# Hybrid block of gated recurrence, spatial gating, attention and feed-forward layer

A Trainium2 kernel in Tile, and a series of changes to it. Each change is traced through the code, then its result is given.

The kernel runs one layer over 512 tokens and 1024 channels: a gated recurrence, a spatially gated MLP and a compressed-plus-causal attention are merged, projected and followed by a feed-forward part. Most weight tiles are listed once in `wlist`, loaded by `wload` in list order, split into an `F32R` high and low part, and handed to the products by `unit()`, which takes no argument. Python generators interleave the work: `run` steps the main tiles and lets a `side` generator advance at a given rate, so the order in which lines are traced depends on the yields. TensorE forms products in PSUM banks, ScalarE and VectorE evacuate and combine them, and DMA moves rows and weights. Tile orders conflicting accesses by what was traced before and gives each tile one of its tag's slots at the first write.

## The inputs

The reference program's inputs, by name, type and shape:

~~~text
x: float32 [1, 512, 1024]
g_pre_mix: float32 [1, 1024]
g_post_mix: float32 [1, 1024]
g_pre_ffn: float32 [1, 1024]
g_post_ffn: float32 [1, 1024]
w_in: float32 [1, 1024, 9776]
gmlp_ln_g: float32 [1, 1024]
gmlp_ln_b: float32 [1, 1024]
gmlp_ws: float32 [1, 4, 128, 128]
gmlp_bs: float32 [1, 4, 128]
nsa_pe_k: float32 [1, 32, 64]
nsa_pe_v: float32 [1, 32, 64]
nsa_wk1: float32 [1, 2048, 256]
nsa_wk2: float32 [1, 256, 64]
nsa_wv1: float32 [1, 2048, 256]
nsa_wv2: float32 [1, 256, 64]
rnn_conv_w: float32 [1, 4, 1024]
rnn_conv_b: float32 [1, 1024]
rnn_wa: float32 [1, 16, 64, 64]
rnn_ba: float32 [1, 1024]
rnn_wx: float32 [1, 16, 64, 64]
rnn_bx: float32 [1, 1024]
rnn_lam: float32 [1, 1024]
w_br_a: float32 [1, 1024, 1024]
w_br_b: float32 [1, 1024, 1024]
w_br_c: float32 [1, 1024, 1024]
w_o: float32 [1, 1024, 1024]
w_ffn_in: float32 [1, 1024, 5632]
w_ffn_out: float32 [1, 2816, 1024]
~~~

## The kernel

This version passes the check below. Parts that the changes do not touch are left out, as marked.

~~~python
from contextlib import ExitStack
import concourse.bass as bass
import concourse.tile as tile
from concourse import mybir
from concourse._compat import with_exitstack
import concourse._compat as _compat
def _quiet(msg, *args, **kwargs):
    pass
_compat.warn_once_per_call_stack = _quiet
_compat.log.warn_once_per_call_stack = _quiet
try:
    import concourse.bass as _b
    _b.log.warn_once_per_call_stack = _quiet
except Exception:
    pass
F32 = mybir.dt.float32
F32R = mybir.dt.float32r
I32 = mybir.dt.int32
AF = mybir.ActivationFunctionType
OP = mybir.AluOpType
PSUM = bass.MemoryType.PSUM
S = 512
D = 1024
NK = 8
G = 4
NCMP = 31
NFF = 22
EPS = 1e-6
GELU_K = 0.044715
GELU_C = 0.7978845608028654
V_PRE, V_POST, V_PREF, V_POSTF, V_LNG, V_LNB = 0, 8, 16, 24, 32, 40
V_CW, V_CB, V_BA, V_BX, V_LAM = 48, 80, 88, 96, 104
NVEC = 112
T_XR, T_U, T_CMP, T_QKV, T_MG = 0, 16, 24, 28, 40
OUT_SHAPE = (S, D)
@with_exitstack
def hybrid_block(ctx: ExitStack, tc: tile.TileContext, A, out):
    nc = tc.nc
    V, SC, GP, PE, SY = nc.vector, nc.scalar, nc.gpsimd, nc.tensor, nc.sync
    const = ctx.enter_context(tc.tile_pool(name="const", bufs=1))
    mid = ctx.enter_context(tc.tile_pool(name="mid", bufs=1))
    stage = ctx.enter_context(tc.tile_pool(name="stage", bufs=2))
    merge = ctx.enter_context(tc.tile_pool(name="merge", bufs=1))
    wts = ctx.enter_context(tc.tile_pool(name="wts", bufs=2))
    big = ctx.enter_context(tc.tile_pool(name="big", bufs=1))
    phase = [None]
    TAGS = {"h": 4, "y": 4, "m": 2}
    PHASES = ({"slab": 3, "wab": 2, "vt": 2, "xc": 1, "tg": 2}, {"q": 2, "k": 1, "v": 1, "P": 2, "yb": 2, "mask": 1, "q32": 2, "tg": 1, "pc": 1},
              {"mo": 4, "x": 2, "gb": 1, "f": 1, "fx": 1})
    BANKS = [{"mm": 6, "tr": 2}, {"mm": 2, "sc": 2, "tr": 3, "o": 1}, {"mm": 6, "tr": 2}]
    psum = [None, None, None]
    def next_banks(i):
        if psum[0]:
            psum[0].__exit__(None, None, None)
        psum[0] = tc.tile_pool(name=f"psum{i}", bufs=1, space=PSUM, reuse_waits="tile")
        psum[1:] = psum[0].__enter__(), BANKS[i]
    def next_phase(i):
        if phase[0]:
            phase[0].__exit__(None, None, None)
        phase_pool.clear()
        phase[0] = tc.tile_pool(name=f"phase{i}", bufs=1, reuse_waits="tile")
        pool = phase[0].__enter__()
        for t in PHASES[i]:
            phase_pool[t] = (pool, PHASES[i][t])
    phase_pool = {}
    cnt = [0]
    def nm(s):
        cnt[0] += 1
        return f"{s}_{cnt[0]}"
    def slab(name, dt=F32, tag="slab", shape=(4, S)):
        pool, bufs = (merge if tag == "m" else big, TAGS[tag]) if tag in TAGS else phase_pool[tag]
        return pool.tile([128, *shape], dt, tag=tag, name=nm(name), bufs=bufs)
    def row(name, dt=F32, tag="row"):
        pool, bufs = phase_pool[tag] if tag in phase_pool else (mid, 6)
        return pool.tile([128, S], dt, tag=tag, name=nm(name), bufs=bufs)
    def bank(tag):
        return psum[1].tile([128, S], F32, tag=tag, name=nm(tag), bufs=psum[2][tag])
    class Pair:
        def __init__(self, name, dt=F32, tag="slab"):
            self.t = [slab(name, dt, tag) for _ in range(2)]
        def __getitem__(self, k):
            return self.t[k // 4][:, k % 4, :]
    def f32(ap):
        return ap.bitcast(F32)
    def split(src, hi, lo, lo_eng=None):
        res["hi"] = SC.activation(hi, src, AF.Copy)
        e = lo_eng or V
        if e is GP:
            GP.tensor_sub(lo, src, f32(hi))
        else:
            res["lo"] = V.tensor_sub(lo, src, f32(hi))
    res = {}
    wlist = []
    def w_in(*tiles):
        wlist.extend((A["w_in"][t], None) for t in tiles)
    def w_branch(i, j0=0, j1=8):
        for j in range(j0, j1):
            w_in(T_MG + 8 * i + j)
            wlist.append((A["w_br"][i, j], None))
    wlist += [(A["w_v"][i], None) for i in range(8)]
    w_in(T_CMP, *range(0, 8, 2), *range(1, 8, 2), *range(8, 16, 2), *range(9, 16, 2), T_CMP + 1)
    wlist.append((A["w_gate"], "gate"))
    w_in(T_CMP + 2, T_CMP + 3)
    w_in(T_MG + 16, T_MG + 17)
    for j in range(8):
        wlist.append((A["w_br"][2, j], None))
        if j < 6:
            w_in(T_MG + 18 + j)
    w_in(*range(T_U, T_U + 8), *range(T_QKV, T_QKV + 3))
    wlist += [(A["w_vp"][0, i], None) for i in range(2)]
    FILL = (3, 2, 3, 8)
    fill = []
    for j in range(8):
        fill += [(A["w_in"][T_MG + j], None), (A["w_br"][0, j], None)]
    for g in range(G):
        wlist += fill[:FILL[g]]
        fill = fill[FILL[g]:]
        if g < G - 1:
            w_in(*range(T_QKV + 3 * g + 3, T_QKV + 3 * g + 6))
        if g == 1:
            wlist += [(A["w_vp"][1, i], None) for i in range(2)]
    w_branch(1)
    wlist += [(A["w_o"][k], t) for k, t in enumerate(["h"] * 4 + ["f"] + ["m"] * 2 + [None])]
    HEAD, LAST, LASTV = 2, 2, 2
    WAIT, STEP = (5, 6, 7), (1, 1, 2)
    wlist += [(A["w_fi"][i], None if i < 2 else "h") for i in range(2 * HEAD)]
    wstop = [len(wlist)]
    NS = 9
    NP = NFF // 2 - NS
    wlist += [(A["w_fo"][i], "y" if i < 2 else None) for i in range(NP)]
    wfirst_half = len(wlist)
    wlist += [(A["w_fo"][NFF // 2 + i], "y" if NP - LAST <= i < NP - 2 else None) for i in range(NP)]
    wready = {}
    wnext = [0]
    wfirst = []
    def wload(upto):
        while wnext[0] < min(upto, wstop[0]):
            i = wnext[0]
            ap, tag = wlist[i]
            raw = stage.tile([128, 1024], F32, tag="raw", name=nm("raw"), bufs=2)
            parts = [slice(0, 512), slice(512, 1024)] if i == 0 else [slice(0, 1024)]
            for n, p in enumerate(parts):
                res["ld"] = (SC if i == n == 0 else SY).dma_start(raw[:, p], ap[:, p])
                if i == 0:
                    x_in(n + 1)
            if tag == "gate":
                hi = lo = wts.tile([128, 1024], F32R, tag="hi", name=nm("hi"), bufs=3)
                SC.activation(hi, raw, AF.Copy)
                r, h = (t.rearrange("p (k m) -> p k m", m=128)[:, :, 64:] for t in (raw, hi))
                V.tensor_sub(h, r, f32(h))
# ... lines 151 to 156 left out
            else:
                hi = wts.tile([128, 1024], F32R, tag="hi", name=nm("hi"), bufs=3)
                lo = wts.tile([128, 1024], F32R, tag="lo", name=nm("lo"), bufs=3)
# ... lines 160 to 192 left out
    def matrix(ps, xh, xl, m=128):
        hi, lo = unit()
        yield from passes(ps, hi, lo, xh, xl, m)
    next_phase(0)
    next_banks(0)
    def const0(shape, name):
        return phase_pool["slab"][0].tile(shape, F32, name=name, bufs=1)
    xt = Pair("xt", tag="m")
    def x_in(k):
        SY.dma_start(xt[k], A["xT"][:, k, :])
# ... lines 203 to 208 left out
    warm = const.tile([128, 1], F32, name="warm")
    V.memset(warm, 0.0)
    SC.activation(warm, warm, AF.Exp)
    ident = const.tile([128, 128], F32, name="ident")
# ... lines 213 to 215 left out
    cmask = const.tile([128, 4, 32], F32, name="cmask")
# ... lines 217 to 220 left out
    seen = const.tile([128, 1], F32, name="seen")
# ... lines 222 to 224 left out
    eps = const.tile([128, 1], F32, name="eps")
    V.memset(eps, EPS)
    def rsqrt(dst, src, n, scale, eps):
        a = const.tile([128, 8], F32, tag="rs_a", name=nm("rs_a"), bufs=2)[:, :n]
        ib = const.tile([128, 8], I32, tag="rs_i", name=nm("rs_i"), bufs=2)[:, :n]
        t = const.tile([128, 8], F32, tag="rs_t", name=nm("rs_t"), bufs=2)[:, :n]
# ... lines 231 to 266 left out
    ssx = const.tile([128, 4], F32, name="ssx")
    rstd = const.tile([128, 4], F32, name="rstd")
    rmul = const.tile([128, 3, 4], F32, name="rmul")
# ... lines 270 to 272 left out
    def norm():
        for i in range(2):
            for c in range(2):
                SC.activation(xr[i][:, c, :], xr[i][:, c, :], AF.Square, accum_out=ssx[:, 2 * i + c:2 * i + c + 1])
            q = slice(2 * i, 2 * i + 2)
            rsqrt(rstd[:, q], ssx[:, q], 2, 1.0 / D, EPS)
            V.tensor_scalar(rmul[:, 0, q], rstd[:, q], GELU_K ** 0.5, None, op0=OP.mult)
            V.tensor_scalar(rmul[:, 1, q], rstd[:, q], GELU_C, None, op0=OP.mult)
            V.tensor_mul(rmul[:, 2, q], rstd[:, q], rstd[:, q])
            yield
        for _ in range(19):
            yield
        rb = bank("tr")
        with tc.issue_after(res["mm"].ins):
            spread(rb, rstd)
        SC.activation(rbs, rb, AF.Copy)
        yield
        for k in range(NK):
            t = row("h32")
            V.scalar_tensor_tensor(t, xt[k], vec[:, V_PRE + k:V_PRE + k + 1], rbs, op0=OP.mult, op1=OP.mult)
            split(t, hh[k], hl[k])
            yield
        with tc.issue_after(res["lo"].ins):
            for e in range(2):
                own = slice(64 * e, 64 * e + 64)
                for i, v in enumerate((V_BA, V_BX)):
                    V.tensor_copy(bia[64 * i:64 * i + 64, e], vec[own, v:v + 8])
            V.tensor_scalar(half[:, 1], vec[:, V_LNG:V_LNG + 8], 0.5, None, op0=OP.mult)
            V.tensor_scalar(half[:, 2], vec[:, V_LNB:V_LNB + 8], 0.5, None, op0=OP.mult)
# ... lines 302 to 304 left out
    lt = const0([128, 6, 8], "lt")
    def softplus():
        for _ in range(4):
            yield
        with tc.issue_after(res["hi"].ins):
            SC.activation(lt[:, 0], lam, AF.Abs)
        SC.activation(lt[:, 1], lt[:, 0], AF.Exp, scale=-1.0)
        yield
        V.tensor_scalar(lt[:, 2], lt[:, 1], 2.0, None, op0=OP.add)
        V.reciprocal(lt[:, 2], lt[:, 2])
        V.tensor_mul(lt[:, 2], lt[:, 2], lt[:, 1])
        V.tensor_mul(lt[:, 3], lt[:, 2], lt[:, 2])
        V.memset(lt[:, 4], 1.0 / 17)
        yield
        for c in (15, 13, 11, 9, 7, 5, 3, 1):
            V.tensor_mul(lt[:, 4], lt[:, 4], lt[:, 3])
            V.tensor_scalar(lt[:, 4], lt[:, 4], 1.0 / c, None, op0=OP.add)
            if c % 4 == 1:
                yield
        V.scalar_tensor_tensor(lt[:, 4], lt[:, 4], 2.0, lt[:, 2], op0=OP.mult, op1=OP.mult)
        V.tensor_scalar(lt[:, 5], lam, -1.0, 0.0, op0=OP.mult, op1=OP.max)
        V.tensor_add(lt[:, 5], lt[:, 5], lt[:, 4])
        V.tensor_scalar(sp4, lt[:, 5], 4.0, None, op0=OP.mult)
        V.tensor_scalar(spm8, lt[:, 5], -8.0, None, op0=OP.mult)
        yield
    def gelu2(x, dst, c=None):
        s = row("gs")
        SC.activation(s, x, AF.Square, scale=GELU_K ** 0.5 if c is None else rmul[:, 0, c:c + 1])
        V.scalar_tensor_tensor(s, s, 1.0, x, op0=OP.add, op1=OP.mult)
        SC.activation(s, s, AF.Tanh, scale=GELU_C if c is None else rmul[:, 1, c:c + 1])
        V.scalar_tensor_tensor(dst, s, 1.0, x, op0=OP.add, op1=OP.mult)
    wab = {}
    def load_wab():
        raw = slab("wabr", shape=(NK, 2, 128))
        for e in range(2):
            own = slice(64 * e, 64 * e + 64)
            for i in range(2):
                for g in range(2):
                    SY.dma_start(raw[64 * i:64 * i + 64, :, e, 64 * g:64 * g + 64], A["wab"][own, g, :, own])
        hi = slab("wabh", F32R, "wab", (NK, 2, 128))
        lo = slab("wabl", F32R, "wab", (NK, 2, 128))
        wab["hi"], wab["lo"] = hi, lo
        for _ in range(4):
            yield
        for k in range(0, NK, 2):
            split(raw[:, k:k + 2], hi[:, k:k + 2], lo[:, k:k + 2])
            yield
    yc = {}
    rec = {}
    def xr_tile(b, c):
        if c == 0:
            rec[b] = dict(R=slab("r", tag="y"), GG=slab("gg", tag="m"), TI=slab("ti"))
        k = 4 * b + c
        ps = bank("mm")
        yield from matrix(ps, hh, hl)
        xc = row("xc")
        def cw(w):
            return vec[:, V_CW + 8 * w + k:V_CW + 8 * w + k + 1]
        SC.activation(xc, ps, AF.Identity, scale=cw(3), bias=vec[:, V_CB + k:V_CB + k + 1])
        for i in (1, 2, 3):
            V.scalar_tensor_tensor(xc[:, i:], ps[:, :S - i], cw(3 - i), xc[:, i:], op0=OP.mult, op1=OP.add)
        yield
        X = [row("x0", F32R), row("x1", F32R)]
        for e in range(2):
            own, other = slice(64 * e, 64 * e + 64), slice(64 - 64 * e, 128 - 64 * e)
            SC.activation(X[e][own], xc[own], AF.Copy)
            V.tensor_sub(X[e][other], xc[own], f32(X[e][own]))
        yield 6
        r, ti = rec[b]["R"][:, c, :], rec[b]["TI"][:, c, :]
        for e in range(2):
            own = slice(64 * e, 64 * e + 64)
            s = row("s", tag="tg")
            pg = bank("tr")
            with tc.issue_after(res["mm"].ins):
                for t, w in enumerate(("hi", "lo")):
                    PE.matmul(pg, wab[w][:, k, e, :], X[e], start=(t == 0), stop=(t == 1))
            SC.activation(s, pg, AF.Sigmoid, bias=bia[:, e, k:k + 1])
            SC.dma_start(ti[own], s[64:])
            SC.dma_start(r[own], s[:64])
            yield
        yield
        V.tensor_mul(ti, ti, xc)
        rec[b]["gates"] = c + 1
        yield
    def rec_batch(b):
        while rec.get(b, {}).get("gates", 0) < 2:
            yield
        r = rec[b]
        r["T"] = slab("t", tag="y" if b else "slab")
        for c in range(4):
            while r["gates"] < min(c + 2, 4):
                yield
            if c == 3:
                yield
                yield
            k = 4 * b + c
            SC.activation(r["T"][:, c, :], r["R"][:, c, :], AF.Tanh, scale=sp4[:, k:k + 1])
        root = SC.activation(r["T"], r["T"], AF.Sqrt, scale=0.25)
        with tc.issue_after(root.ins):
            for c in range(4):
                a = r["R"][:, c, :]
                SC.activation(a, a, AF.Exp, scale=spm8[:, 4 * b + c:4 * b + c + 1])
        yield
    def rec_scan(b):
        r = rec[b]
        for c in range(4):
            k = 4 * b + c
            a, t, ti = (r[n][:, c, :] for n in ("R", "T", "TI"))
            V.scalar_tensor_tensor(t, a, 1.0, t, op0=OP.add, op1=OP.mult)
            V.tensor_mul(t, t, ti)
            yield
            V.tensor_tensor_scan(ti, a, t, 0.0, op0=OP.mult, op1=OP.add)
            yield
    def rg_tile(b, c):
        ps = bank("mm")
        yield from matrix(ps, hh, hl)
        gelu2(ps, rec[b]["GG"][:, c, :])
        rec[b]["gelu"] = c + 1
    def rec_out(b):
        yc["h", b], yc["l", b] = slab("ych", F32R, "y"), slab("ycl", F32R, "y")
        for c in range(4):
            while rec[b].get("gelu", 0) <= c:
                yield
            y = row("yc32")
            V.tensor_mul(y, rec[b]["TI"][:, c, :], rec[b]["GG"][:, c, :])
            split(y, yc["h", b][:, c, :], yc["l", b][:, c, :])
            yield
    gm = {}
    def gmlp_prep():
        gw = slab("gw", tag="wab", shape=(3, S)).rearrange("p i (g t) -> p i g t", g=G)
        wsT, rwb = gm["ws"], gm["rwb"] = gw[:, 0], gw[:, 1:3]
        GP.dma_start(wsT, A["wsT"])
# ... lines 437 to 446 left out
    def v_half(f):
        if f == 0:
            gm["v"] = [slab("vt", tag="vt", shape=(2, D)) for _ in range(2)]
        b = [bank("mm") for _ in range(4)]
        def product(c, i, kk, t, hi, lo):
            k = 2 * i + kk
            x, w = ((gh, hi), (gl, hi), (gh, lo))[t]
            res["mm"] = PE.matmul(b[c], x[k][:, c * 128:(c + 1) * 128], w[:, kk * 512:kk * 512 + 512],
                                  start=(k == 0 and t == 0), stop=(k == NK - 1 and t == 2))
        for i in range(4 - LASTV):
            hi, lo = unit()
            if f == 0:
                for kk in range(2):
                    for t in range(3):
                        for c in range(4):
                            product(c, i, kk, t, hi, lo)
                        yield
                continue
            for c in range(4):
                for kk in range(2):
                    for t in range(3):
                        product(c, i, kk, t, hi, lo)
                yield
        us = [unit() for _ in range(LASTV)]
        for c in range(4):
            for i in range(LASTV):
                for kk in range(2):
                    for t in range(3):
                        product(c, 4 - LASTV + i, kk, t, *us[i])
                yield
            gelu2(b[c], gm["v"][c // 2][:, c % 2, f * 512:f * 512 + 512], c)
    def v_norm():
        st = const0([128, 4, 2, 6], "bnst")
        ag = const.tile([128, 4, 2], F32, name="bnag")
        sd = const.tile([128, 2, 4], F32, name="bnsd")
# ... lines 482 to 495 left out
    sums = tc.dram_tile([NS, 2, 128, 2, 512], F32, name="sums")
    def sums_prep(first):
        r = {}
        for _ in range(first):
            yield
        for s in range(NS + 1):
            if s:
                x = r[s - 1]
                with tc.issue_after(res["lo"].ins):
                    V.tensor_sub(x[:, 1, 0], x[:, 1, 1], x[:, 1, 0])
                V.tensor_add(x[:, 0, 0], x[:, 0, 0], x[:, 1, 0])
                V.tensor_tensor(x[:, :, 1], x[:, :, 1], x[:, 0:1, 0].to_broadcast([128, 2, 512]), op=OP.subtract)
                for i in range(2):
                    SY.dma_start(sums[s - 1, i], x[:, :, i])
            if s < NS:
                x = r[s] = slab("fo", shape=(2, 2, 512))
                for n in range(2):
                    with tc.issue_after(res["ld"].ins):
                        SY.dma_start(x[:, n].rearrange("p a n -> p (a n)"), A["w_fo"][n * (NFF // 2) + NFF // 2 - NS + s])
            yield
            yield
    ya = {}
    def u_tile(j):
# ... lines 519 to 530 left out
        cb = mid.tile([128, 1, 128], F32, tag="cb", name=nm("cb"), bufs=2)
# ... lines 532 to 541 left out
    gates = const.tile([128, 4, 64], F32, name="gates")
    kcb = const.tile([128, G, 64], F32, name="kcb")
    vch = const.tile([128, S], F32R, name="vch")
    vcl = const.tile([128, S], F32R, name="vcl")
    GP.memset(kcb, 0.0)
    comp = {}
    def gate_tile():
        ps = bank("mm")
        w, _ = unit()
        for k in range(NK):
            for t, x in enumerate((hh, hl)):
                PE.matmul(ps, w[:, k * 128:k * 128 + 128], x[k], start=(k == t == 0), stop=(k == NK - 1 and t == 1))
            if k % 4 == 3:
                yield
        s = row("gsig")
        SC.activation(s[:64], ps[64:], AF.Copy)
        V.tensor_add(s[:64], s[:64], ps[:64])
        SC.activation(s[:64], s[:64], AF.Sigmoid)
        yield
        pt = bank("tr")
        for c in range(4):
            PE.transpose(pt[:, c * 64:(c + 1) * 64], s[:64, c * 128:(c + 1) * 128], ident[:64, :64])
        V.tensor_copy(gates.rearrange("p c h -> p (c h)"), pt[:, :256])
        V.tensor_scalar(gates[:, 0, 0:48:3], gates[:, 0, 0:48:3], seen, None, op0=OP.mult)
        yield
    def cmp_tile(i):
        kv, pr = divmod(i, 2)
        if i == 0:
            x = slab("xcmp", tag="xc", shape=(2, G, 8, 34))
            comp[0], comp[1] = x[:, 0], x[:, 1]
        X = comp[kv][:, :, :, 1:33]
        ps = bank("mm")
        yield from matrix(ps, *((gh, gl) if i == 0 else (hh, hl)))
        for g in range(2):
            src = ps[g * 64:(g + 1) * 64].rearrange("p (m r e) -> p m r e", r=8, e=2)
            dst = X[:, 2 * pr + g].rearrange("p r m -> p m r")
            if i == 0:
                r = rbs[g * 64:(g + 1) * 64].rearrange("p (m r e) -> p m r e", r=8, e=2)
                V.tensor_mul(dst[0:64], src[:, :, :, 0], r[:, :, :, 0])
                V.tensor_mul(dst[64:128], src[:, :, :, 1], r[:, :, :, 1])
            else:
                SC.activation(dst[0:64], src[:, :, :, 0], AF.Copy)
                V.tensor_copy(dst[64:128], src[:, :, :, 1])
        yield
    def compress(kv):
# ... lines 587 to 593 left out
        X = comp[kv]
# ... lines 595 to 611 left out
        pb = mid.tile([128, 2, 1], F32, tag="pb", name=nm("pb"), bufs=2)
# ... lines 613 to 661 left out
    def q_tile(g, p):
        if p == 0:
            at[g] = dict(q=slab("q", F32R, "q"), q32=[None, None])
        Q = at[g]["q"]
# ... lines 666 to 676 left out
    def k_tile(g):
        K = slab("K", F32R, "k", (2, 2, S))
# ... lines 679 to 687 left out
    def v_pair(n):
        us = [unit() for _ in range(2)]
        bs = [bank("mm") for _ in range(2)]
        for c in range(4):
# ... lines 692 to 700 left out
            if c == 1:
                while n == 1 and 1 not in done:
                    yield
                VV = slab("V", F32R, "v", (4, 2, 2, 2, 64))
# ... lines 705 to 711 left out
    def cmp_probs(g):
# ... lines 713 to 720 left out
        P = at[g]["pc"] = row("pc", tag="pc").rearrange("p (a h n) -> p a h n", a=4, h=4)
        P3 = P.rearrange("p a h n -> p (a h) n")
        st = mid.tile([128, 2, 4, 4], F32, tag="pcst", name=nm("pcst"), bufs=2)
# ... lines 724 to 737 left out
    def late(g):
        return 3 if g < G - 1 else 2
    def cmp_values(g):
        P = at[g]["pc"]
        pt = bank("tr")
        for a in range(4):
            PE.transpose(pt[:, a * 128:(a + 1) * 128], P[:, a].rearrange("p h n -> p (h n)"), ident)
        PT = [row("pct", F32R) for _ in range(2)]
        for p in range(2):
            own, other = slice(64 * p, 64 * p + 64), slice(64 - 64 * p, 128 - 64 * p)
            SC.activation(PT[p][own], pt[own], AF.Copy)
            V.tensor_sub(PT[p][other], pt[own], f32(PT[p][own]))
        yield
        gs = slice(128 * g, 128 * g + 128)
        for p in range(2):
            po = bank("tr")
            PE.matmul(po, vch[:, gs], PT[p], start=True, stop=False)
            PE.matmul(po, vcl[:, gs], PT[p], start=False, stop=True)
            t = yb["y"][2 * g + p]
            n = 128 * late(g)
            SC.activation(t[:, n:], po[:, n:], AF.Copy)
            V.tensor_add(t[:, :n], t[:, :n], po[:, :n])
            yield
    class Unit:
        po = {}
        def __init__(self, g, a, brs):
            self.g, self.a, self.brs, self.n = g, a, brs, 128 * (a + 1)
            self.blocks = [(br, kt) for br in brs for kt in range(a + 1)]
            self.last = (1, a)
            self.pt = {}
        def part(self, j, br):
            o = self.brs.index(br) * self.n
            return self.T[:, j, o:o + self.n]
        def scores(self, j):
            g, a, n, brs = self.g, self.a, self.n, self.brs
            w = len(brs)
            if j == 0:
                self.T = slab("P", tag="P")
                self.st = mid.tile([128, 3, 4, w], F32, tag="ast", name=nm("ast"), bufs=3)
# ... lines 777 to 779 left out
            for i in range(2):
                PE.matmul(ps[:, :w * n].rearrange("p (b n) -> p b n", b=w), lhs, K[:, i, brs[0]:brs[-1] + 1, :n],
                          start=(i == 0), stop=(i == 1))
            for b, br in enumerate(brs):
                t = self.part(j, br)
                V.tensor_tensor_reduce(out=t, in0=ps[:, b * n:b * n + n], in1=mask[0][:, S - n:], scale=-0.125,
                                       scalar=3.0e38, op0=OP.add, op1=OP.min, accum_out=st[:, 0, j, b:b + 1])
                SC.activation(t, t, AF.Exp, scale=-1.0, bias=st[:, 0, j, b:b + 1],
                              accum_out=st[:, 1, j, b:b + 1])
            if j == 3:
                V.reciprocal(st[:, 2], st[:, 1])
                gt = gates[:, a, 12 * g:12 * g + 12].rearrange("p (h b) -> p h b", b=3)
                V.tensor_mul(st[:, 2], st[:, 2], gt[:, :, 1 + brs[0]:2 + brs[-1]])
                own = 0 if w == 2 else 2
                for i in range(own):
                    t = self.part(i, brs[0])
                    SC.activation(t, t, AF.Copy, scale=st[:, 2, i, 0:1])
                for b, br in enumerate(brs):
                    o = b * n
                    t = self.T[:, own:4, o:o + n]
                    V.tensor_tensor(t, t, st[:, 2, own:4, b:b + 1].to_broadcast([128, 4 - own, n]), op=OP.mult)
        def turn(self, br, kt):
            pt = bank("tr")
            for j in range(4):
                PE.transpose(pt[:, j * 128:(j + 1) * 128], self.part(j, br)[:, kt * 128:(kt + 1) * 128], ident)
            ph, pl = row("ph", F32R), row("pl", F32R)
            split(pt, ph, pl)
            self.pt[br, kt] = ph, pl
        def values(self, br, kt):
            g, a = self.g, self.a
            if br == 0 and kt == 0:
                Unit.po[g, a] = bank("o")
            po, VV = Unit.po[g, a], at["v", g // 2]
            ph, pl = self.pt.pop((br, kt))
            for t, x in enumerate((ph, pl)):
                PE.matmul(po, VV[:, kt, g % 2, br].rearrange("p i d -> p (i d)"), x,
                          start=(br == 0 and kt == 0 and t == 0), stop=(br == 1 and kt == a and t == 1))
            if br == 1 and kt == a:
                o = Unit.po.pop((g, a)).rearrange("p (c r q) -> p c r q", c=2, r=2)
                t = [yb["y"].t[g // 2][64 * r:64 * r + 64, 2 * (g % 2):2 * (g % 2) + 2, a * 128:(a + 1) * 128]
                     for r in range(2)]
                for i in (1, 0):
                    for r in range(2):
                        x = o[64 * i:64 * i + 64, :, r, :]
                        if i and a < late(g):
                            SC.activation(t[r], x, AF.Copy)
                        else:
                            V.tensor_add(t[r], t[r], x)
                if a == late(g) - 1:
                    ready.add(g)
    mask = [None]
    def mask_in():
        mask[0] = slab("mask", tag="mask", shape=(S,))
        GP.memset(mask[0], 0.0)
        GP.affine_select(mask[0][:, 384:], mask[0][:, 384:], pattern=[[-1, 128]], compare_op=OP.is_ge,
                         fill=-1e30, base=0, channel_multiplier=1)
    def attention(fills):
        slot = [0]
        LAG_T, LAG_V, LAG_C, LAG_K = 3, 3, 2, 3
        def steps(g, slots):
            units = [Unit(g, 0, (0, 1)), Unit(g, 1, (0, 1))] + [Unit(g, a, (br,)) for a in range(2, 4) for br in range(2)]
            SQ = [(n, j) for n in range(len(units)) for j in range(4)]
            TQ = [(n, b) for n, u in enumerate(units) for b in u.blocks]
            VQ = list(TQ)
            sdone, tdone, tslot = {}, {}, {}
            cs = lambda n: 2 * max(107, 53 * (units[n].a + 1)) / 1e3
            left = sum(cs(n) for n, _ in SQ) + len(TQ) * 0.41 + len(VQ) * 0.43
            k = 0
            while SQ or TQ or VQ:
                room = left / max(slots - k, 1)
                k += 1
                t = slot[0]
                ns = 0
                while room > 0:
                    if VQ and tslot.get(VQ[0], 1e9) + LAG_V <= t and (VQ[0][1] != units[VQ[0][0]].last or units[VQ[0][0]].a < late(g) or g in cmp_done):
                        n, b = VQ.pop(0)
                        units[n].values(*b)
                        c = 0.43
                    elif TQ and sdone.get(TQ[0][0], 1e9) + LAG_T <= t and len(TQ) + 3 > len(VQ):
                        n, b = TQ.pop(0)
                        units[n].turn(*b)
                        tslot[n, b] = t
                        if b == units[n].blocks[-1]:
                            tdone[n] = t
                        c = 0.41
# ... lines 865 to 878 left out
        def cmp_step():
            wait[0] += 1
            if wait[0] % LAG_C == 0:
                next(compressed, None)
        def chain():
# ... lines 884 to 890 left out
        compressed = chain()
        for g, fill in enumerate(fills):
            body = steps(g, 22 - LAG_K)
            more = True
            age = 0
            for kind, gen in fill:
                while kind == "k" and more:
                    more = next(body, False)
                    slot[0] += 1
                    cmp_step()
                for _ in gen:
                    slot[0] += 1
                    age += 1
                    cmp_step()
                    if age > LAG_K and next(body, None) is None:
                        more = False
                        done.add(g)
# ... lines 908 to 910 left out
    def yb_split():
        yb["h"], yb["l"] = Pair("ybh", F32R, "y"), Pair("ybl", F32R, "y")
        for k in range(NK):
            split(yb["y"][k], yb["h"][k], yb["l"][k])
        yield
    mg = {}
    def gate_part(b, j):
        ps = bank("mm")
        yield from matrix(ps, hh, hl)
        if b == "b":
            if j == 0:
                mg["t"] = slab("tg", tag="fx")
            t = mg["t"][:, j % 4, :]
        else:
            t = row("tg", tag="tg")
        mg[b, j] = t
        res["tanh"] = SC.activation(t, ps, AF.Tanh, scale=0.5)
    def branch_part(b, j, y):
        ps = bank("mm")
        yield from matrix(ps, y["h"], y["l"])
        if "m" not in mg:
            mg["m"] = Pair("merged", tag="m")
        t = mg.pop((b, j))
        m = mg["m"][j]
        if b == "c":
            V.scalar_tensor_tensor(m, t, 1.0, ps, op0=OP.add, op1=OP.mult)
        else:
            V.scalar_tensor_tensor(t, t, 1.0, ps, op0=OP.add, op1=OP.mult)
            V.tensor_add(m, m, t)
            if b == "b":
                if j == 0:
                    mg["h"], mg["l"] = Pair("mh", F32R, "mo"), Pair("ml", F32R, "mo")
                split(m, mg["h"][j], mg["l"][j])
    def rows_in():
        gb = slab("gb", tag="gb", shape=(2, D))
        res["gb"] = gb
        SC.dma_start(gb[:, 0], bass.AP(tensor=A["grow"].tensor, offset=A["grow"].offset, ap=[[0, 128], [1, D]]))
        SC.dma_start(gb[:, 1], bass.AP(tensor=A["grow"].tensor, offset=A["grow"].offset + D,
                                       ap=[[0, 128], [1, D]]))
        V.tensor_scalar(gb[:, 0], gb[:, 0], -0.25, None, op0=OP.mult)
        V.tensor_scalar(gb[:, 1], gb[:, 1], -0.5, None, op0=OP.mult)
        xs = [slab("xr", tag="x", shape=(2, D)) for _ in range(2)]
        for i in range(2):
            SC.dma_start(xs[i], A["x"][:, 2 * i:2 * i + 2, :])
        res["x"] = [xs[c // 2][:, c % 2, :] for c in range(4)]
        res["ss"] = const.tile([128, 4, 4], F32, name="ss")
        res["A"] = {(i, f): slab("A", F32R, "y", (2, 4, 256)) for i in range(2) for f in range(2)}
    WO = ((0, 1), (2,), (3,))
    def wo_pass(n):
        b = {}
        for c in WO[n]:
            for f in range(2):
                b[c, f] = bank("mm")
        for k in range(NK):
            if n == 0:
                res["w", k] = unit()
# ... lines 967 to 976 left out
    def root2(dst, src, n):
        t = const.tile([128, 3, 2], F32, tag="r2", name=nm("r2"), bufs=2)
# ... lines 979 to 985 left out
    def wo_norm(n):
# ... lines 987 to 1016 left out
        F = res["F"]
# ... lines 1018 to 1038 left out
    def token_sums():
        F = res["F"]
# ... lines 1041 to 1087 left out
    class Prep:
        def __init__(self):
            self.raw, self.g = {}, {}
            self.own = None
        def tiles(self):
            w = [[wts.tile([128, 1024], F32R, tag=t, name=nm(t), bufs=3) for t in ("hi", "lo")] for _ in range(3)]
# ... lines 1094 to 1105 left out
        def load(self, j):
# ... lines 1107 to 1111 left out
            else:
                r = [stage.tile([128, 1024], F32, tag="raw", name=nm("raw"), bufs=2) for _ in range(2)]
# ... lines 1114 to 1116 left out
        def steps(self, j):
            if j >= NFF:
                return []
            if self.own is None:
                self.tiles()
            g = self.own[(j - HEAD) % 2]
            r, T = self.raw[j], self.T
            B = {"B11": r[0][:, :512], "B21": r[0][:, 512:], "B12": r[1][:, :512], "B22": r[1][:, 512:]}
            def b_pair():
                split(r[0], *g["B11", "B21"])
            def t13():
                V.tensor_sub(T[:, 0], B["B11"], B["B12"])
                V.tensor_sub(T[:, 1], B["B22"], B["B12"])
            def t24():
                V.tensor_add(T[:, 2], B["B22"], T[:, 0])
                V.tensor_sub(T[:, 3], B["B21"], T[:, 2])
            def s13():
                split(T[:, 0:2, :].rearrange("p a n -> p (a n)"), *g["T1", "T3"])
            def s22():
                split(B["B22"], *g["B22"])
            def s24():
                split(T[:, 2:4, :].rearrange("p a n -> p (a n)"), *g["T2", "T4"])
            self.g[j] = g
            return [b_pair, t13, t24, s13, s22, s24]
    prep = Prep()
    PRODUCTS = {"P1": ("B11", (0, 0)), "P2": ("B21", (0, 1)), "P3": ("B22", "S4"), "P4": ("T4", (1, 1)),
# ... lines 1143 to 1163 left out
        def keep(j, n):
            SC.activation(st[j][n], st[j]["P1"], AF.Copy)
# ... lines 1166 to 1228 left out
    def fpair(i):
        return ff["all"][i // 2][:, i % 2 * 2:i % 2 * 2 + 2, :].rearrange("p a n -> p (a n)")
# ... lines 1231 to 1237 left out
    def block(ps, c, i, hi, lo, start):
        q = slice(c * 128, (c + 1) * 128)
        for kk in range(2):
            k = 2 * i + kk
            ws = slice(kk * 512, kk * 512 + 512)
            for t, (x, w) in enumerate(((ff["h"], hi), (ff["h"], lo), (ff["l"], hi))):
                PE.matmul(ps, x[k][:, q], w[:, ws], start=(start and kk == t == 0),
                          stop=(kk == 1 and t == 2), skip_group_check=True)
    def down_first():
        b = res["b0"] = [bank("mm") for _ in range(4)]
        res["gf"] = [row("gf") for _ in range(2)]
        for i in range(2):
            SC.dma_start(res["gf"][i], bass.AP(tensor=A["grow"].tensor, offset=A["grow"].offset + 2 * D + 512 * i,
                                               ap=[[0, 128], [1, 512]]))
            V.tensor_scalar(res["gf"][i], res["gf"][i], -0.5, None, op0=OP.mult)
        res["y"] = Pair("yo", tag="y")
        for i in range(NP):
            hi, lo = unit()
# ... lines 1256 to 1259 left out
    class Seven:
        def __init__(self):
            self.keep = [slab("kS", tag="h", shape=(8, 256)) for _ in range(2)]
            self.w, self.x = {}, {}
            self.turn = 0
        def raw(self):
            tag = (None, "m", "y", "y")[self.turn % 4]
            self.turn += 1
            if tag:
                r = slab("raw3", tag=tag, shape=(2, 1024))
                return r[:, 0], r[:, 1]
            return [stage.tile([128, 1024], F32, tag="raw", name=nm("raw"), bufs=2) for _ in range(2)]
        def stream(self):
            return [wts.tile([128, 1024], F32R, tag=t, name=nm(t), bufs=3) for t in ("hi", "lo")]
        def prep_a(self, s):
            i = NP + s
            r0, r1 = self.raw()
            SY.dma_start(r0, A["w_fo"][i])
            SY.dma_start(r1.rearrange("p (a n) -> p a n", a=2), sums[s, 0])
            yield
            w1 = self.stream()
            split(r0, *w1)
            yield
            w2 = slab("w2", F32R, "mo", (2, 1024))
            w2 = w2[:, 0], w2[:, 1]
            split(r1, *w2)
            yield
            F, k = fpair(i), self.keep[s // 8][:, s % 8]
            V.tensor_sub(F[:, 256:512], F[:, :256], F[:, 256:512])
            V.tensor_sub(k, F[:, 768:], F[:, 256:512])
            yield
            u = slab("ua", F32R, "mo", (2, 1024))
            split(F[:, :768], u[:, 0, :768], u[:, 1, :768])
            split(k, u[:, 0, 768:], u[:, 1, 768:])
# ... lines 1294 to 1395 left out
    def down_last():
        b = res["b1"]
        def close(c):
# ... lines 1399 to 1403 left out
            t = const.tile([128, 3], F32, tag="cl", name=nm("cl"), bufs=2)
# ... lines 1405 to 1425 left out
        for c in range(4):
# ... lines 1427 to 1429 left out
            close(c)
    def run(main, side=None, rate=1.0, keep=False):
        credit = 0.0
        late = []
        for m in main:
            for w in m:
                for x in late:
                    x[0] -= 1
                if late and late[0][0] <= 0:
                    if next(late[0][1], 0) == 0:
                        late.pop(0)
                if w:
                    late.append([w, m])
                    break
                credit += rate
                while side is not None and credit >= 1.0:
                    credit -= 1.0
                    if next(side, 0) == 0:
                        side = None
            credit += rate
        for _, m in late:
            for _ in m:
                pass
        if side is not None and not keep:
            for _ in side:
                pass
    def seq(*gens):
        for g in gens:
            for _ in g:
                yield 1
    def both(*gens):
        gens = list(gens)
        while gens:
            for g in list(gens):
                if next(g, 0) == 0:
                    gens.remove(g)
                else:
                    yield 1
    def rnn(b):
        return [t(b, c) for t in (xr_tile, rg_tile) for c in range(4)]
    def qkv(g):
        return [q_tile(g, 0), q_tile(g, 1), k_tile(g)] + ([v_pair(g // 2)] if g % 2 == 0 else [])
    def branch(b, y, j0=0, j1=8):
        r = []
        for j in range(j0, j1):
            r += [gate_part(b, j), branch_part(b, j, y)]
        return r
    run([v_half(0), v_half(1), cmp_tile(0)], seq(norm(), load_wab()))
    side = seq(softplus(), rec_batch(0), rec_batch(1), rec_scan(0), rec_out(0), rec_scan(1), rec_out(1))
    run(rnn(0) + rnn(1) + [cmp_tile(1), gate_tile(), cmp_tile(2), cmp_tile(3)], side, 0.3, True)
    run([compress(0), gate_part("c", 0), gate_part("c", 1)], side)
    yc["h"], yc["l"] = ([yc[n, k // 4][:, k % 4, :] for k in range(NK)] for n in "hl")
    ahead = [x for j in range(8) for x in [branch_part("c", j, yc)] + ([gate_part("c", j + 2)] if j < 6 else [])]
    prep_fo = sums_prep(1)
    def then(gen):
        yield from gen
        next(prep_fo, None)
    run([then(x) for x in ahead], seq(compress(1), gmlp_prep(), v_norm()))
    run([then(u_tile(j)) for j in range(8)])
    next_phase(1)
    next_banks(1)
    for tag in ("sc", "sc", "o"):
        bank(tag)
    mask_in()
    run(qkv(0))
    run([], seq(cmp_probs(0)))
    fill = [("a", x) for x in branch("a", ya)]
    fills = []
    for g in range(G):
        fills.append(fill[:FILL[g]])
        fill = fill[FILL[g]:]
        if g < G - 1:
            fills[g] += list(zip("qqkv", qkv(g + 1)))
    attention(fills)
    run([], yb_split())
    next_phase(2)
    next_banks(2)
    rows_in()
    run(branch("b", yb))
    with tc.issue_after(res["tanh"].ins):
        SC.activation(warm, warm, AF.Sqrt)
    run([wo_pass(0)])
    first, second = wo_norm(0), wo_norm(1)
    run([wo_pass(1)], first, 1.0, True)
    run([wo_pass(2)], both(first, second), 2.0)
    run([ffn_head(HEAD)], seq(wo_norm(2), token_sums()))
    first = down_first()
    ffn_fast(HEAD, NFF, first)
    with tc.issue_after(res["silu"].ins):
        SC.activation(warm, warm, AF.Sqrt)
    sv = Seven()
    run([first], seq(sv.prep_a(0), sv.prep_a(1)), 1.0)
    sweeps(sv)
    run([down_last()])
    phase[0].__exit__(None, None, None)
    psum[0].__exit__(None, None, None)
def _tiles(w):
    k, n = w.shape
    return w.reshape(k // 128, 128, n // 128, 128).transpose(2, 1, 0, 3)
def _cols(v):
    return v.reshape(-1, 128).T
def _layout(inp):
    import numpy as np
# ... lines 1533 to 1583 left out
def kernel(**inputs):
# ... lines 1585 to 1590 left out
    for name, a in arrays.items():
        feed[f"in_{name}"] = a
        aps[name] = nc.dram_tensor(f"in_{name}", a.shape, mybir.dt.from_np(a.dtype), kind="ExternalInput").ap()
    out = nc.dram_tensor("out", (S, D), F32, kind="ExternalOutput").ap()
# ... lines 1595 to 1599 left out
~~~

## The check

Each version is built for the chip and then run in the instruction-level simulator with its race detector on. The run must end, and the outputs must be finite and agree with the reference within bounds. A version can fail by a data race (a PSUM bank conflict among them), a semaphore race, a deadlock, NaN or inf, wrong values, a read of memory that it has not written, or a refusal by the build. The simulator fills memory that was never written with NaN and refuses most reads of bytes that still belong to an earlier tile. Tile gives a tile its slot at its first write; tiles of one tag take their slots in the order in which the code first writes them, while other ready work may be reordered; a deadlock over slots is found when the kernel is built.

## Change 1, to the kernel above

~~~diff
--- before.py
+++ after.py
@@ -98,9 +98,9 @@
             w_in(T_MG + 8 * i + j)
             wlist.append((A["w_br"][i, j], None))
     wlist += [(A["w_v"][i], None) for i in range(8)]
-    w_in(T_CMP, *range(0, 8, 2), *range(1, 8, 2), *range(8, 16, 2), *range(9, 16, 2), T_CMP + 1)
+    w_in(T_CMP, *range(0, 8, 2), *range(1, 8, 2))
     wlist.append((A["w_gate"], "gate"))
-    w_in(T_CMP + 2, T_CMP + 3)
+    w_in(T_CMP + 1, T_CMP + 2, *range(8, 16, 2), *range(9, 16, 2), T_CMP + 3)
     w_in(T_MG + 16, T_MG + 17)
     for j in range(8):
         wlist.append((A["w_br"][2, j], None))
~~~

The change moves the gate weights, `T_CMP + 1` and `T_CMP + 2` ahead of the second group of recurrent tiles in `wlist`, and leaves the list of tiles passed to `run` as it was. Two things are to be checked: whether the order of `wlist` matches the order in which `rnn(1)`, `cmp_tile` and `gate_tile` call `unit()`, and whether the `"gate"` entry, whose `hi` and `lo` are one tile, reaches `gate_tile`.

`unit()` takes no argument, and `wload` reads `wlist[i]` with `i = wnext[0]`, so each call receives the next entry. After `T_CMP` for `cmp_tile(0)` the list now reads 0, 2, 4, 6, 1, 3, 5, 7, the gate, `T_CMP + 1`, `T_CMP + 2`, 8, 10, 12, 14, 9, 11, 13, 15, `T_CMP + 3`. The calls come from `rnn(0) + rnn(1) + [cmp_tile(1), gate_tile(), cmp_tile(2), cmp_tile(3)]`. The eight of `rnn(0)` agree. The ninth, `xr_tile(1, 0)`, needs tile 8 and receives the gate. Calls nine to nineteen all receive another call's weights; the twentieth, `cmp_tile(3)`, agrees again.

The gate entry sets `hi = lo` and overwrites columns 64 and up of each block with a rounding remainder. `xr_tile(1, 0)` multiplies by it as an ordinary pair. `gate_tile` is call eighteen and receives tile 13, whose columns 64 and up are 64 other channels, yet it adds `ps[64:]` to `ps[:64]`.

Every tile is 1024 columns wide, so no shape is refused. The second recurrent half, two of the four `cmp_tile` results and the gates are computed from wrong weights.

Verdict: it gives wrong values.

Result: the version gave wrong values.

~~~text
output 0 (1, 512, 1024): relative error 2.821e-01 (under 2e-2 is asked for); farthest at (0, 134, 50): -2.882282018661499 for 0.7108654379844666
~~~

## Change 2, to the kernel above

This one passes the check and is taken as given; a later change starts from it.

~~~diff
--- before.py
+++ after.py
@@ -760,11 +760,12 @@
             yield
     class Unit:
         po = {}
+        count = 0
         def __init__(self, g, a, brs):
             self.g, self.a, self.brs, self.n = g, a, brs, 128 * (a + 1)
             self.blocks = [(br, kt) for br in brs for kt in range(a + 1)]
             self.last = (1, a)
-            self.pt = {}
+            self.pt, self.pr = {}, {}
         def part(self, j, br):
             o = self.brs.index(br) * self.n
             return self.T[:, j, o:o + self.n]
@@ -798,10 +799,18 @@
                     o = b * n
                     t = self.T[:, own:4, o:o + n]
                     V.tensor_tensor(t, t, st[:, 2, own:4, b:b + 1].to_broadcast([128, 4 - own, n]), op=OP.mult)
+                for br, kt in self.blocks:
+                    i = Unit.count % 8
+                    Unit.count += 1
+                    x = turned["P"][i // 4][:, i % 4, :]
+                    self.pr[br, kt] = x
+                    o = self.brs.index(br) * n + kt * 128
+                    SY.dma_start(f32(x).rearrange("p (h n) -> p h n", h=4), self.T[:, :, o:o + 128])
         def turn(self, br, kt):
             pt = bank("tr")
+            x = self.pr.pop((br, kt))
             for j in range(4):
-                PE.transpose(pt[:, j * 128:(j + 1) * 128], self.part(j, br)[:, kt * 128:(kt + 1) * 128], ident)
+                PE.transpose(pt[:, j * 128:(j + 1) * 128].bitcast(F32R), x[:, j * 128:(j + 1) * 128], turned["i"])
             ph, pl = row("ph", F32R), row("pl", F32R)
             split(pt, ph, pl)
             self.pt[br, kt] = ph, pl
@@ -828,6 +837,11 @@
                 if a == late(g) - 1:
                     ready.add(g)
     mask = [None]
+    turned = {}
+    def turned_in():
+        i = turned["i"] = phase_pool["q"][0].tile([128, 128], F32R, name="idr", bufs=1)
+        SC.activation(i, ident, AF.Copy)
+        turned["P"] = [slab("Pr", F32R, "m") for _ in range(2)]
     def mask_in():
         mask[0] = slab("mask", tag="mask", shape=(S,))
         GP.memset(mask[0], 0.0)
@@ -835,7 +849,7 @@
                          fill=-1e30, base=0, channel_multiplier=1)
     def attention(fills):
         slot = [0]
-        LAG_T, LAG_V, LAG_C, LAG_K = 3, 3, 2, 3
+        LAG_T, LAG_V, LAG_C, LAG_K = 4, 3, 2, 3
         def steps(g, slots):
             units = [Unit(g, 0, (0, 1)), Unit(g, 1, (0, 1))] + [Unit(g, a, (br,)) for a in range(2, 4) for br in range(2)]
             SQ = [(n, j) for n in range(len(units)) for j in range(4)]
@@ -914,6 +928,13 @@
             split(yb["y"][k], yb["h"][k], yb["l"][k])
         yield
     mg = {}
+    kept = tc.dram_tile([2, NK, 128, S], F32, name="kept")
+    def merged_in():
+        m = mg["m"] = Pair("merged", tag="m")
+        for j in range(NK):
+            GP.dma_start(m[j], kept[0, j])
+            mg["a", j] = row("ya")
+            GP.dma_start(mg["a", j], kept[1, j])
     def gate_part(b, j):
         ps = bank("mm")
         yield from matrix(ps, hh, hl)
@@ -931,16 +952,22 @@
         if "m" not in mg:
             mg["m"] = Pair("merged", tag="m")
         t = mg.pop((b, j))
+        if b == "c":
+            m = mg["m"][j]
+            V.scalar_tensor_tensor(m, t, 1.0, ps, op0=OP.add, op1=OP.mult)
+            GP.dma_start(kept[0, j], m)
+            return
+        V.scalar_tensor_tensor(t, t, 1.0, ps, op0=OP.add, op1=OP.mult)
+        if b == "a":
+            GP.dma_start(kept[1, j], t)
+            return
         m = mg["m"][j]
-        if b == "c":
-            V.scalar_tensor_tensor(m, t, 1.0, ps, op0=OP.add, op1=OP.mult)
-        else:
-            V.scalar_tensor_tensor(t, t, 1.0, ps, op0=OP.add, op1=OP.mult)
-            V.tensor_add(m, m, t)
-            if b == "b":
-                if j == 0:
-                    mg["h"], mg["l"] = Pair("mh", F32R, "mo"), Pair("ml", F32R, "mo")
-                split(m, mg["h"][j], mg["l"][j])
+        with tc.issue_after(res["lo"].ins):
+            V.tensor_add(m, m, mg["a", j])
+        V.tensor_add(m, m, t)
+        if j == 0:
+            mg["h"], mg["l"] = Pair("mh", F32R, "mo"), Pair("ml", F32R, "mo")
+        split(m, mg["h"][j], mg["l"][j])
     def rows_in():
         gb = slab("gb", tag="gb", shape=(2, D))
         res["gb"] = gb
@@ -1491,6 +1518,7 @@
     for tag in ("sc", "sc", "o"):
         bank(tag)
     mask_in()
+    turned_in()
     run(qkv(0))
     run([], seq(cmp_probs(0)))
     fill = [("a", x) for x in branch("a", ya)]
@@ -1504,6 +1532,7 @@
     run([], yb_split())
     next_phase(2)
     next_banks(2)
+    merged_in()
     rows_in()
     run(branch("b", yb))
     with tc.issue_after(res["tanh"].ins):
~~~

## Change 3, to the kernel above

This one passes the check and is taken as given; a later change starts from it.

~~~diff
--- before.py
+++ after.py
@@ -121,11 +121,11 @@
             wlist += [(A["w_vp"][1, i], None) for i in range(2)]
     w_branch(1)
     wlist += [(A["w_o"][k], t) for k, t in enumerate(["h"] * 4 + ["f"] + ["m"] * 2 + [None])]
-    HEAD, LAST, LASTV = 2, 2, 2
+    HEAD, LAST, LASTV = 2, 1, 2
     WAIT, STEP = (5, 6, 7), (1, 1, 2)
     wlist += [(A["w_fi"][i], None if i < 2 else "h") for i in range(2 * HEAD)]
     wstop = [len(wlist)]
-    NS = 9
+    NS = 10
     NP = NFF // 2 - NS
     wlist += [(A["w_fo"][i], "y" if i < 2 else None) for i in range(NP)]
     wfirst_half = len(wlist)
@@ -1263,7 +1263,7 @@
             self.w, self.x = {}, {}
             self.turn = 0
         def raw(self):
-            tag = (None, "m", "y", "y")[self.turn % 4]
+            tag = (None, "gb", "y", "y")[self.turn % 4]
             self.turn += 1
             if tag:
                 r = slab("raw3", tag=tag, shape=(2, 1024))
@@ -1480,7 +1480,7 @@
     run([compress(0), gate_part("c", 0), gate_part("c", 1)], side)
     yc["h"], yc["l"] = ([yc[n, k // 4][:, k % 4, :] for k in range(NK)] for n in "hl")
     ahead = [x for j in range(8) for x in [branch_part("c", j, yc)] + ([gate_part("c", j + 2)] if j < 6 else [])]
-    prep_fo = sums_prep(1)
+    prep_fo = sums_prep(0)
     def then(gen):
         yield from gen
         next(prep_fo, None)
~~~

## Change 4, to the kernel above

~~~diff
--- before.py
+++ after.py
@@ -98,9 +98,9 @@
             w_in(T_MG + 8 * i + j)
             wlist.append((A["w_br"][i, j], None))
     wlist += [(A["w_v"][i], None) for i in range(8)]
-    w_in(T_CMP, *range(0, 8, 2), *range(1, 8, 2), *range(8, 16, 2), *range(9, 16, 2), T_CMP + 1)
+    w_in(T_CMP, *range(0, 8, 2), *range(1, 8, 2), T_CMP + 1)
     wlist.append((A["w_gate"], "gate"))
-    w_in(T_CMP + 2, T_CMP + 3)
+    w_in(T_CMP + 2, *range(8, 16, 2), *range(9, 16, 2), T_CMP + 3)
     w_in(T_MG + 16, T_MG + 17)
     for j in range(8):
         wlist.append((A["w_br"][2, j], None))
@@ -353,7 +353,7 @@
     rec = {}
     def xr_tile(b, c):
         if c == 0:
-            rec[b] = dict(R=slab("r", tag="y"), GG=slab("gg", tag="m"), TI=slab("ti"))
+            rec[b] = dict(R=slab("r", tag="y" if b else "m"), GG=slab("gg", tag="m"), TI=slab("ti"))
         k = 4 * b + c
         ps = bank("mm")
         yield from matrix(ps, hh, hl)
@@ -375,9 +375,8 @@
             own = slice(64 * e, 64 * e + 64)
             s = row("s", tag="tg")
             pg = bank("tr")
-            with tc.issue_after(res["mm"].ins):
-                for t, w in enumerate(("hi", "lo")):
-                    PE.matmul(pg, wab[w][:, k, e, :], X[e], start=(t == 0), stop=(t == 1))
+            for t, w in enumerate(("hi", "lo")):
+                PE.matmul(pg, wab[w][:, k, e, :], X[e], start=(t == 0), stop=(t == 1))
             SC.activation(s, pg, AF.Sigmoid, bias=bia[:, e, k:k + 1])
             SC.dma_start(ti[own], s[64:])
             SC.dma_start(r[own], s[:64])
@@ -390,7 +389,7 @@
         while rec.get(b, {}).get("gates", 0) < 2:
             yield
         r = rec[b]
-        r["T"] = slab("t", tag="y" if b else "slab")
+        r["T"] = slab("t")
         for c in range(4):
             while r["gates"] < min(c + 2, 4):
                 yield
@@ -405,8 +404,6 @@
                 a = r["R"][:, c, :]
                 SC.activation(a, a, AF.Exp, scale=spm8[:, 4 * b + c:4 * b + c + 1])
         yield
-    def rec_scan(b):
-        r = rec[b]
         for c in range(4):
             k = 4 * b + c
             a, t, ti = (r[n][:, c, :] for n in ("R", "T", "TI"))
@@ -1475,9 +1472,10 @@
             r += [gate_part(b, j), branch_part(b, j, y)]
         return r
     run([v_half(0), v_half(1), cmp_tile(0)], seq(norm(), load_wab()))
-    side = seq(softplus(), rec_batch(0), rec_batch(1), rec_scan(0), rec_out(0), rec_scan(1), rec_out(1))
-    run(rnn(0) + rnn(1) + [cmp_tile(1), gate_tile(), cmp_tile(2), cmp_tile(3)], side, 0.3, True)
-    run([compress(0), gate_part("c", 0), gate_part("c", 1)], side)
+    side = seq(softplus(), rec_batch(0), rec_out(0), rec_batch(1), rec_out(1))
+    run(rnn(0) + [cmp_tile(1), gate_tile(), cmp_tile(2)], side, 0.6, True)
+    run(rnn(1) + [cmp_tile(3)], side, 0.6, True)
+    run([gate_part("c", 0), compress(0), gate_part("c", 1)], side)
     yc["h"], yc["l"] = ([yc[n, k // 4][:, k % 4, :] for k in range(NK)] for n in "hl")
     ahead = [x for j in range(8) for x in [branch_part("c", j, yc)] + ([gate_part("c", j + 2)] if j < 6 else [])]
     prep_fo = sums_prep(1)
~~~

The change interleaves the recurrent halves with the compression and gate tiles, folds `rec_scan` into `rec_batch`, moves `R` and `T` to other tags, and drops an `issue_after`. Two things are to be checked: whether the new `wlist` order equals the order of `unit()` calls, and whether the slots of `m`, `slab` and `y` free up in the order that `R`, `GG`, `TI` and `T` need.

After `T_CMP` the list reads 0, 2, 4, 6, 1, 3, 5, 7, `T_CMP + 1`, the gate, `T_CMP + 2`, 8 to 14 even, 9 to 15 odd, `T_CMP + 3`, then `T_MG + 16` and `T_MG + 17`. The calls are the eight of `rnn(0)`, `cmp_tile(1)`, `gate_tile()`, `cmp_tile(2)`, the eight of `rnn(1)`, `cmp_tile(3)` and two of `gate_part`. Entry and call agree at each step.

Tag `m` has two slots: `R` and `GG` of half 0 follow `xt`, whose readers in `norm` are traced earlier. `GG` of half 1 needs one back, and `R` of half 0 is last read by the scan now inside `rec_batch(0)`, which does not need that `GG`. Tag `slab` has three: `TI`, `T`, then `TI` of half 1. `T` of half 1 is fourth, and `side` puts `rec_batch(0)` and `rec_out(0)`, the last readers of the first two, before it. Tag `y` has four for `R` of half 1 and four `ych`/`ycl` tiles; that `R` is last read in `rec_batch(1)`, before `rec_out(1)` writes.

The dropped `issue_after` was only an issue order; the products still depend on `X` and `wab`.

Verdict: it passes the check.

Result: the version passed the check.

## Change 5, on top of change 2

~~~diff
--- before.py
+++ after.py
@@ -760,12 +760,11 @@
             yield
     class Unit:
         po = {}
-        count = 0
         def __init__(self, g, a, brs):
             self.g, self.a, self.brs, self.n = g, a, brs, 128 * (a + 1)
             self.blocks = [(br, kt) for br in brs for kt in range(a + 1)]
             self.last = (1, a)
-            self.pt, self.pr = {}, {}
+            self.pt = {}
         def part(self, j, br):
             o = self.brs.index(br) * self.n
             return self.T[:, j, o:o + self.n]
@@ -799,18 +798,10 @@
                     o = b * n
                     t = self.T[:, own:4, o:o + n]
                     V.tensor_tensor(t, t, st[:, 2, own:4, b:b + 1].to_broadcast([128, 4 - own, n]), op=OP.mult)
-                for br, kt in self.blocks:
-                    i = Unit.count % 8
-                    Unit.count += 1
-                    x = turned["P"][i // 4][:, i % 4, :]
-                    self.pr[br, kt] = x
-                    o = self.brs.index(br) * n + kt * 128
-                    SY.dma_start(f32(x).rearrange("p (h n) -> p h n", h=4), self.T[:, :, o:o + 128])
         def turn(self, br, kt):
             pt = bank("tr")
-            x = self.pr.pop((br, kt))
             for j in range(4):
-                PE.transpose(pt[:, j * 128:(j + 1) * 128].bitcast(F32R), x[:, j * 128:(j + 1) * 128], turned["i"])
+                PE.transpose(pt[:, j * 128:(j + 1) * 128], self.part(j, br)[:, kt * 128:(kt + 1) * 128], ident)
             ph, pl = row("ph", F32R), row("pl", F32R)
             split(pt, ph, pl)
             self.pt[br, kt] = ph, pl
~~~

The change removes the DMA copies into `Pr` and transposes probabilities from `self.T` with `ident` again, keeping `turned_in`, `LAG_T` of 4 and the `kept` buffer. Two things are to be checked: whether the `Pr` tiles, now never written, leave the `m` slots available to `merged_in`, and whether each `P` slab stays intact until `turn` has read all its blocks at that lag.

`turned_in` still asks for two `Pr` tiles of tag `m`, but no line writes them now. A slot is given at the first write, so they take none of the two. The first `merged` pair is written for branch `"c"` and last read by the eight stores `GP.dma_start(kept[0, j], m)`. `merged_in` writes its own pair from `kept` after those stores, with both slots released. Its eight `ya` rows share six `row` slots. The seventh waits for `V.tensor_add(m, m, mg["a", j])` at `j = 0`, which reads only `m[0]` and the first `ya`, both loaded earlier on that queue, so no circle forms.

`turn` reads `self.T` through `self.part`. Tag `P` has two slots, and a slab is released only after all its accessors, including these transposes, so a later unit's first write cannot land on unread blocks. `LAG_T` of 4 only delays a turn. The transposes need the old slab, `ident` and a `tr` bank, never the waiting slab. `len(TQ) + 3 > len(VQ)` leaves at most three turned blocks unused, six `ph`/`pl` rows, and `values` frees them.

Verdict: it passes the check.

Result: the version passed the check.

## Change 6, on top of change 4

~~~diff
--- before.py
+++ after.py
@@ -98,9 +98,9 @@
             w_in(T_MG + 8 * i + j)
             wlist.append((A["w_br"][i, j], None))
     wlist += [(A["w_v"][i], None) for i in range(8)]
-    w_in(T_CMP, *range(0, 8, 2), *range(1, 8, 2), T_CMP + 1)
+    w_in(T_CMP, *range(0, 8, 2), *range(1, 8, 2))
     wlist.append((A["w_gate"], "gate"))
-    w_in(T_CMP + 2, *range(8, 16, 2), *range(9, 16, 2), T_CMP + 3)
+    w_in(T_CMP + 1, T_CMP + 2, *range(8, 16, 2), *range(9, 16, 2), T_CMP + 3)
     w_in(T_MG + 16, T_MG + 17)
     for j in range(8):
         wlist.append((A["w_br"][2, j], None))
~~~

The change moves `T_CMP + 1` from before the gate weights to after them in `wlist`, without touching the tile lists given to `run`. Two things are to be checked: whether `cmp_tile(1)` and `gate_tile` each obtain their own weights from `unit()`, and whether the entry tagged `"gate"`, with `hi` and `lo` sharing one tile, is used only by the products written for that layout.

`unit()` hands out entries in list order. In the version it starts from, the first of the two interleaved runs is `rnn(0) + [cmp_tile(1), gate_tile(), cmp_tile(2)]`, and the diff leaves it so. After `T_CMP` and the eight tiles of `rnn(0)`, the list now holds the gate, `T_CMP + 1`, `T_CMP + 2`. The ninth call is `cmp_tile(1)`, so it receives the gate. The tenth is `gate_tile`, so it receives `T_CMP + 1`. From `T_CMP + 2` on, entry and call agree again.

The gate entry has `hi = lo`, and `V.tensor_sub(h, r, f32(h))` turns columns 64 and up of each block into rounding remainders. Only `gate_tile` is written for that: it takes `w, _ = unit()` and adds `ps[64:]` to `ps[:64]`. Here `cmp_tile(1)` runs `matrix` over it and stores the products as groups 2 and 3 of `comp[0]`. `gate_tile` adds channels 64 to 127 of `T_CMP + 1` onto channels 0 to 63 and takes the sigmoid.

Both tiles are 1024 columns wide, so nothing is refused. `gates` scales the attention probabilities in `scores`, so wrong gates and wrong compressed inputs reach the output.

Verdict: it gives wrong values.

Result: the version gave wrong values.

~~~text
output 0 (1, 512, 1024): relative error 1.041e-01 (under 2e-2 is asked for); farthest at (0, 0, 1011): -0.5849428176879883 for 1.548966884613037
~~~

## Change 7, on top of change 3

~~~diff
--- before.py
+++ after.py
@@ -1480,7 +1480,7 @@
     run([compress(0), gate_part("c", 0), gate_part("c", 1)], side)
     yc["h"], yc["l"] = ([yc[n, k // 4][:, k % 4, :] for k in range(NK)] for n in "hl")
     ahead = [x for j in range(8) for x in [branch_part("c", j, yc)] + ([gate_part("c", j + 2)] if j < 6 else [])]
-    prep_fo = sums_prep(0)
+    prep_fo = sums_prep(1)
     def then(gen):
         yield from gen
         next(prep_fo, None)
~~~

The change makes `sums_prep` yield once before its first pass, with `NS` still 10. Two things are to be checked: whether the `next(prep_fo, None)` calls made by `then` suffice to reach the pass at `s = NS` that stores `sums[NS - 1]`, and whether the last `fo` slab's accesses are all issued before `next_phase(1)` closes its pool.

`ahead` holds eight `branch_part` and six `gate_part` tiles, and eight `u_tile` follow. Each is wrapped in `then`, which calls `next(prep_fo, None)` once its tile has ended, and `run` finishes every tile before it returns. That makes 22 calls. With `sums_prep(1)` the first call stops at the initial yield, and each pass ends in two yields, so pass `s` begins at call `2 + 2s`. Pass `s = NS = 10` begins at call 22, the last. It takes `x = r[9]`, forms the differences and issues both stores to `sums[9]` before its first yield, skipping the load because `s < NS` is false. So all ten sums are stored.

The last `fo` slab is loaded in pass 9 at call 20, from rows `11 - 10 + 9 = 10` and 21 of `w_fo`, and read at call 22. `next_phase(1)` stands after that `run`, so every access is traced while the pool is open. Each slab is touched in two consecutive passes only, so two overlap, within the three `slab` slots. `prep_a` reads `sums` much later in the code, ordered behind those stores.

Verdict: it passes the check.

Result: the version passed the check.

## Change 8, on top of change 4

~~~diff
--- before.py
+++ after.py
@@ -391,14 +391,9 @@
         r = rec[b]
         r["T"] = slab("t")
         for c in range(4):
-            while r["gates"] < min(c + 2, 4):
-                yield
-            if c == 3:
-                yield
-                yield
             k = 4 * b + c
             SC.activation(r["T"][:, c, :], r["R"][:, c, :], AF.Tanh, scale=sp4[:, k:k + 1])
-        root = SC.activation(r["T"], r["T"], AF.Sqrt, scale=0.25)
+        root = SC.activation(r["T"], r["T"], AF.Sqrt, scale=1.0 / 16)
         with tc.issue_after(root.ins):
             for c in range(4):
                 a = r["R"][:, c, :]
~~~

The change removes the waits inside the Tanh loop of `rec_batch` and changes the scale of the Sqrt activation from 0.25 to 1/16. Two things are to be checked: whether `xr_tile` has issued its writes to `R[:, c]` for every `c` before the Tanh reads them, and whether the new scale gives `T` the magnitude that `rec_out` and the later products expect.

`xr_tile` writes `R[:, c]` with `SC.dma_start(r[own], s[:64])` after its `yield 6`. `run` then counts six main steps and gives the waiting tiles one call per main step. Each needs five calls: two for `e`, one bare yield, one setting `gates`, one to end. The first call comes at main step 8 or later, so the fourth tile writes `R[:, 3]` no earlier than step 23. The side reaches `rec_batch(0)` on its twelfth step, after eleven yields of `softplus`, within 22 main steps at rate 0.6. From there it polls for `gates` of 2 and gets three side steps per five main steps, so it leaves with 2 or 3, before the fourth tile's first call, which comes at least seven main steps after `gates` reaches 2. All four Tanh activations are then traced at once.

The Tanh for `c = 3` thus reads `R[:, 3]` before its write is traced, and nothing orders it behind that DMA. `R` of half 0 has tag `m`, whose slots held `xt`; those bytes still belong to `xt`, and the read is refused.

The scale is a second fault: the root becomes 1/4 where 1/2 stood, halving `T` and, through the linear scan, `yc`. The refused read comes before any output.

Verdict: it reads memory that it has not written, or goes out of bounds.

Result: the version read memory that it had not written, or went out of bounds.

~~~text
RuntimeError: Attempt to read data for sbuf tensor r_86_613 (id: 99) accessed memory that's potentially conflicting with
  - xt_1_79 (line 72, id: 6)
~~~
